# A change to a kernel

A Trainium2 kernel in Tile. Each change is traced through the code before it is run; then its result is given, and at the end why.

## The inputs

From the reference program:

~~~python
D_MODEL = 1024
BATCH = 1
SEQ = 512
DEPTH = 1
GM_WIDTH = D_MODEL // 2
GM_GROUPS = 8
GM_CHUNK = 128
DIL_PAIRS = ((128, 1), (512, 4), (2048, 16))
N_DIL = len(DIL_PAIRS)
HEADS_PER_GROUP = 8
HEAD_DIM = 64
ATT_WIDTH = HEADS_PER_GROUP * HEAD_DIM
N_ATT_HEADS = N_DIL * HEADS_PER_GROUP
ATT_BLOCK = 128
NEG_INF = -1e30
REL_BUCKETS = 32
REL_MAX_EXACT = 16
REL_MAX_DIST = 2048
N_EXPERTS = 32
TOP_K = 4
D_EXPERT = D_MODEL
SWIGLU_LIMIT = 7.0
SWIGLU_ALPHA = 1.702
MOE_BLOCK = 128
DN_ALPHA = (2 * DEPTH) ** 0.25
DN_BETA = (8 * DEPTH) ** -0.25
LN_EPS = 1e-5
UV_COLS = 2 * GM_WIDTH
QKV_COLS = N_DIL * 3 * ATT_WIDTH
GATE_COLS = 2 * D_MODEL
IN_COLS = UV_COLS + QKV_COLS + GATE_COLS
_first_inputs = first_inputs
_narrow_inputs = first_inputs
GRID_W = 64
CTX_LEN = 256
M_HEADS = 4
M_DH = 128
M_W = M_HEADS * M_DH
M_CHUNK = 128
CONV_W = 3
N_GATES = 4 * M_HEADS
A_HEADS = 8
A_KV = 2
A_REP = A_HEADS // A_KV
A_DH = 64
A_W = A_HEADS * A_DH
A_KVW = A_KV * A_DH
Q_BLOCK = 128
def setup_inputs(seed=0):
    out = dict(first_inputs(seed))
    for name, value in second_inputs(seed + 1).items():
        if name != "x":
            out[name + "_2"] = value
    return out
def setup_inputs(seed=0):
    import zlib
    import numpy as np
    out = dict(_drawn_inputs(seed))
    spreads = {}
    factors = {'conv_b_2': 64.0, 'mh_norm_w_2': 3.776}
    for name, (base, spread) in spreads.items():
        noise = np.random.default_rng([zlib.crc32(name.encode()), seed]).standard_normal(out[name].shape)
        drawn = base * np.exp(spread * noise) if base else spread * noise
        out[name] = __import__('jax').numpy.asarray(drawn.astype(out[name].dtype))
    for name, factor in factors.items():
        out[name] = (out[name] * factor).astype(out[name].dtype)
    return out
~~~

## The kernel

This version passes the check below. Parts that the changes do not touch are left out, as marked.

~~~python
import numpy as np
from contextlib import ExitStack
import concourse.bass as bass
import concourse.tile as tile
from concourse import mybir
F32 = mybir.dt.float32
F32R = mybir.dt.float32r
BF = mybir.dt.bfloat16
I32 = mybir.dt.int32
U32 = mybir.dt.uint32
AF = mybir.ActivationFunctionType
OP = mybir.AluOpType
AX = mybir.AxisListType
PSUM = bass.MemoryType.PSUM
DRAM = bass.MemoryType.DRAM
T = 512
D = 1024
NB = 4
# ... lines 19 to 25 left out
def rsqrt(E, v, n, iters=4, np_=128):
# ... lines 27 to 40 left out
def ln_stats(E, srcs, eps=1e-5, np_=128):
# ... lines 42 to 45 left out
        st = p.tile([128, len(pieces), 6], F32, tag=f"ln_st{len(pieces)}", name="ln_st", bufs=3)[0:np_]
# ... lines 47 to 51 left out
    return mv, rsqrt(E, v, n, np_=np_)
def split(E, hi, lo, src, lo_eng=None, hi_eng=None):
    (hi_eng or E.nc.scalar.copy)(hi, src)
    (lo_eng or E.nc.vector).tensor_tensor(lo, src, hi, OP.subtract)
def row_bcast(E, pool, col, name, add=0.0):
# ... lines 57 to 62 left out
        ps = E.ps.tile([128, 512], F32, tag="ps", name="ps")
# ... lines 64 to 72 left out
        raw = E.wraw.tile([128, 2, D], F32, tag="wraw", name="graw")
        raw2 = E.wraw.tile([128, 2, D], F32, tag="wraw", name="graw2")
# ... lines 75 to 81 left out
def load_split(E, src, lo_eng=None):
    nc = E.nc
    raw = E.wraw.tile([128, 2048], F32, tag="wraw", name="wraw")
    nc.sync.dma_start(raw, src)
    hi = E.whi.tile([128, 2048], F32R, tag="whi", name="whi")
    lo = E.whi.tile([128, 2048], F32R, tag="wlo", name="wlo")
    split(E, hi, lo, raw, lo_eng)
    return hi, lo
def mm3(E, ps, a, b, start, stop):
    mm = E.nc.tensor.matmul
    mm(ps, a[0], b[0], start=start, stop=False)
    mm(ps, a[0], b[1], start=False, stop=False)
    mm(ps, a[1], b[0], start=False, stop=stop)
def gemm_A(E, pieces, xh, xl, evac, kt=8):
    w = 2048 // kt
    for c, src in enumerate(pieces):
        hi, lo = load_split(E, src)
        hi = hi.rearrange("p (k n) -> p k n", k=kt)
        lo = lo.rearrange("p (k n) -> p k n", k=kt)
        for t in range(w // 128):
            ps = E.ps.tile([128, 512], F32, tag="ps", name="psA")
# ... lines 103 to 106 left out
def gemm_B(E, pieces, lhs, evac, kt=8, nb=NB):
    per = kt // 4
    for c in range(len(pieces) // per):
        pss = [E.ps.tile([128, 512], F32, tag="ps", name="psB") for _ in range(nb)]
        for q in range(per):
            hi, lo = load_split(E, pieces[c * per + q])
            hi = hi.rearrange("p (k n) -> p k n", k=4)
            lo = lo.rearrange("p (k n) -> p k n", k=4)
# ... lines 115 to 120 left out
def block1(E, a, x1_out):
    nc, tc = E.nc, E.tc
    with ExitStack() as ctx:
        ent = ctx.enter_context
        E.wraw = ent(tc.tile_pool(name="wraw", bufs=3))
        E.whi = ent(tc.tile_pool(name="whi", bufs=2))
        E.work = ent(tc.tile_pool(name="work1", bufs=2))
        ps = E.ps = ent(tc.tile_pool(name="ps1", bufs=8, space=PSUM))
        keep = ent(tc.tile_pool(name="keep1", bufs=1))
        dr = ent(tc.tile_pool(name="dr1", bufs=1, space=DRAM))
# ... lines 131 to 148 left out
            p = ps.tile([128, T], F32, tag="ps", name="pt")
            for b in range(NB):
                nc.tensor.transpose(p[:, b * 128:(b + 1) * 128], x[:, b, j * 128:(j + 1) * 128], E.ident)
            f = work.tile([128, T], F32, tag="hf", name="hf")
# ... lines 153 to 167 left out
        for hf in range(2):
            src = a["gm_b_s"]
# ... lines 170 to 173 left out
        gemm_B(E, [win[i] for i in range(0, 2)], lambda k, b: (hh[:, k, b * 128:b * 128 + 128], hl[:, k, b * 128:b * 128 + 128]), ev_v)
# ... lines 175 to 177 left out
        gemm_A(E, [win[i] for i in range(2, 4)], hh, hl, ev_u)
# ... lines 179 to 187 left out
        gemm_A(E, [win[i] for i in range(4, 8)], hh, hl, ev_ga)
# ... lines 189 to 191 left out
            p = ps.tile([128, NB, 128], F32, tag="ps", name="psg")
# ... lines 193 to 197 left out
            s = work.tile([128, NB, 128], F32, tag="hf", name="sg")
# ... lines 199 to 216 left out
        for g in range(3):
            kw = 256 if g == 0 else 128
            W = kw + 128
# ... lines 220 to 222 left out
            p = ps.tile([128, 512], F32, tag="ps", name="psb")
            nc.tensor.matmul(p[0:8, 0:256], rb[:, g * 8:g * 8 + 8], oh[:, g, :], start=True, stop=True)
            nd, top, st = ((129, 255, 1), (128, 127, 1), (32, 127, 4))[g]
# ... lines 226 to 228 left out
            src = bass.AP(scr.tensor, scr.offset + 127, [[W - 1, 128], [128 * W, 8], [1, kw]])
# ... lines 230 to 235 left out
        for g in range(3):
            base = 8 + 6 * g
# ... lines 238 to 246 left out
            def lhs(k, b):
# ... lines 248 to 253 left out
            for hp in range(4):
                po = ps.tile([128, 512], F32, tag="ps", name="po")
                for i in range(2):
                    h = 2 * hp + i
                    r = slice(64 * i, 64 * i + 64)
                    for u0, nu, nk in batches:
                        kw = nk * 128
                        S = ps.tile([128, nu, kw], F32, tag="ps", name="S")
                        for ui in range(nu):
                            u = u0 + ui
                            k0 = u * 128 + 128 - kw
# ... lines 265 to 268 left out
                        L = work.tile([128, nu, kw], F32, tag="L", name="L")
# ... lines 270 to 276 left out
                        pt = ps.tile([128, nu, nk, 128], F32, tag="ps", name="pt")
# ... lines 278 to 280 left out
                        PT = work.tile([128, nu, nk, 128], F32, tag="PT", name="PT")
# ... lines 282 to 290 left out
        late = tc.alloc_tile_pool(name="late1", bufs=1)
# ... lines 292 to 295 left out
                p = ps.tile([8, T], F32, tag="ps", name="pst")
# ... lines 297 to 315 left out
        bl = late.tile([128, 4, T], F32R, name="bl")
        for hp in range(4):
            for g in range(3):
                p = ps.tile([128, T], F32, tag="ps", name="pw")
# ... lines 320 to 323 left out
            split(E, bh[:, hp, :], bl[:, hp, :], OT[0][:, hp, :])
        gts = {}
        def ev_gb(t, p):
            gts[t] = late.tile([128, T], F32, tag="gt", name="gt", bufs=4)
            nc.scalar.activation(gts[t], p, AF.Sigmoid)
        def ev_b(t, p):
            gt = gts.pop(t)
            nc.vector.tensor_tensor(gt, gt, p, OP.mult)
            nc.gpsimd.tensor_tensor(mg[:, t, :], mg[:, t, :], gt, OP.add)
        for i in range(4):
            gemm_A(E, [win[26 + i]], hh, hl, lambda t, p: ev_gb(2 * i + t, p))
            if i % 2:
                gemm_A(E, [a["wbb"][i // 2]], bh, bl, lambda t, p: ev_b(4 * (i // 2) + t, p), kt=4)
        gemv(E, a["wada"], scb, mod, 16, 32, bada)
        late.release()
        apool.release()
        hpool.release()
        fin = ent(tc.tile_pool(name="fin1", bufs=1))
        mh = fin.tile([128, 8, T], F32R, name="mh")
        ml = fin.tile([128, 8, T], F32R, name="ml")
        for j in range(8):
            split(E, mh[:, j, :], ml[:, j, :], mg[:, j, :])
        E.work = fin
# ... lines 347 to 353 left out
        def ev_o(c, b, p):
            s = slice(c * 512, c * 512 + 512)
            t = work.tile([128, 512], F32, tag="hf", name="t")
            nc.vector.tensor_tensor(t, p, g1b[:, s], OP.mult)
            nc.vector.scalar_tensor_tensor(xr[:, b, s], xr[:, b, s], ALPHA, t, op0=OP.mult, op1=OP.add)
# ... lines 359 to 365 stand in the diff
    mod = E.mod
    with ExitStack() as ctx:
        ent = ctx.enter_context
        ps = E.ps = ent(tc.tile_pool(name="ps2", bufs=6, space=PSUM))
        pt = ent(tc.tile_pool(name="pt2", bufs=2, space=PSUM))
# ... lines 371 to 379 stand in the diff
        sh2b = row_bcast(E, pre, mod[:, 24:32], "sh2b")
        z = pre.tile([128, D], F32, name="z")
        nc.gpsimd.memset(z, 0.0)
        for b in range(NB):
            nc.scalar.dma_start(yd[b * 128:(b + 1) * 128, :], z)
        h2 = pre.tile([128, NB, D], F32, name="h2")
        h2T = pre.tile([128, 8, T], F32, name="h2T")
        wr = pre.tile([128, 8, 32], F32, name="wr")
        nc.scalar.dma_start(wr, a["wrouter"])
# ... lines 389 to 394 stand in the diff
            for hf in range(2):
                nc.scalar.dma_start(braw[32 * hf:32 * hf + 32, :], a["bexp"][:, m, :])
            nc.scalar.copy(btmp, braw)
            nc.vector.tensor_copy(ball[0:32, m, :], btmp[0:32, :])
# ... lines 399 to 404 stand in the diff
                for j in range(4):
                    nc.tensor.transpose(p[:, j, :], h2[:, b, (j4 * 4 + j) * 128:(j4 * 4 + j + 1) * 128], E.ident)
                nc.scalar.copy(h2T[:, j4 * 4:j4 * 4 + 4, b * 128:b * 128 + 128], p)
        A = pre.tile([128, NB, 64], F32, name="A")
        W = pre.tile([128, NB, 32], F32, name="W")
        for b in range(NB):
            p = ps.tile([128, 32], F32, tag="ps", name="pl")
# ... lines 412 to 423 left out
            nc.vector.tensor_scalar(e4, m8[:, 0:4], m8[:, 0:1], None, op0=OP.subtract)
            nc.scalar.activation(e4, e4, AF.Exp)
            nc.vector.tensor_reduce(s1[:, 0:1], e4, axis=AX.X, op=OP.add)
# ... lines 427 to 429 left out
            nc.vector.tensor_tensor(oh, E.iota[:, None, 0:32].to_broadcast([128, 4, 32]),
                                    f8[:, 0:4, None].to_broadcast([128, 4, 32]), OP.is_equal)
            nc.vector.tensor_reduce(A[:, b, 0:32], oh.rearrange("p j e -> p e j"), axis=AX.X, op=OP.add)
            nc.vector.tensor_copy(A[:, b, 32:64], A[:, b, 0:32])
            nc.vector.tensor_tensor(oh, oh, e4[:, :, None].to_broadcast([128, 4, 32]), OP.mult)
            nc.vector.tensor_reduce(W[:, b, :], oh.rearrange("p j e -> p e j"), axis=AX.X, op=OP.add)
# ... lines 436 to 442 stand in the diff
        p = ps.tile([128, 512], F32, tag="ps", name="pc2")
        for b in range(NB):
            nc.tensor.matmul(p[0:64, 0:1], A[:, b, :], E.ones[:, 0:1], start=(b == 0), stop=(b == NB - 1))
        nc.vector.tensor_copy(cs[:, 0:1], p[0:64, 0:1])
        nc.vector.scalar_tensor_tensor(cs[:, 1:2], cs[:, 0:1], 32.0, E.pidx32[0:64, :], op0=OP.mult, op1=OP.subtract)
# ... lines 448 to 454 stand in the diff
        p = ps.tile([128, 512], F32, tag="ps", name="po")
        nc.tensor.matmul(p[0:1, 0:32], E.pidx32[0:32, :], perm[0:32, :], start=True, stop=True)
        order = rt.tile([1, 32], I32, name="order")
        nc.vector.tensor_copy(order, p[0:1, 0:32])
        AT = pre.tile([32, 2, T], F32, name="AT")
        for i, src in enumerate((A, W)):
            p = ps.tile([32, T], F32, tag="ps", name="pat")
            for b in range(NB):
                nc.tensor.transpose(p[:, b * 128:b * 128 + 128], src[:, b, 0:32], E.ident)
            nc.vector.tensor_copy(AT[:, i, :], p)
        Ar = pre.tile([128, NB, 32], F32, name="Ar")
        Wr = rt.tile([128, NB, 32], F32, name="Wr")
        for i, dst in enumerate((Ar, Wr)):
            p = ps.tile([128, NB, 32], F32, tag="ps", name="par")
            for b in range(NB):
                nc.tensor.matmul(p[:, b, :], AT[:, i, b * 128:b * 128 + 128], perm[0:32, :], start=True, stop=True)
            nc.vector.tensor_copy(dst, p)
        posm = rt.tile([128, NB, 32], F32, name="posm")
        p = ps.tile([128, NB, 32], F32, tag="ps", name="pp")
        for b in range(NB):
            for c in range(b + 1):
                nc.tensor.matmul(p[:, b, :], E.triu1 if c == b else E.ones, Ar[:, c, :], start=(c == 0), stop=(c == b))
# ... lines 477 to 560 stand in the diff
            nc.sync.dma_start(pos, ovt[bass.DynSlice(it, 1)].rearrange("o p c -> p (o c)"))
            bc = wk.tile([64, 1], F32, tag="obc", name="obc", bufs=1)
            nc.sync.dma_start(bc, ovb[bass.DynSlice(it, 1)].rearrange("o p -> p o"))
            bcr = wk.tile([64, 1], F32R, tag="obcr", name="obcr", bufs=1)
            nc.vector.tensor_copy(bcr, bc)
# ... lines 566 to 574 stand in the diff
        lng = fin.tile([128, D], F32, name="lng2")
        lnb = fin.tile([128, D], F32, name="lnb2")
        nc.scalar.dma_start(lng, bcast_row(a["ln2_g"], D))
        nc.scalar.dma_start(lnb, bcast_row(a["ln2_b"], D))
# ... lines 579 to 610 stand in the diff
            k = 4 * hf + j
# ... lines 612 to 666 stand in the diff
    nc.scalar.dma_start(s2, bcast_row(a["c_2"], D))
    nc.scalar.activation(s2, s2, AF.Silu)
    sx = pool.tile([128, D], F32, name="sx2")
    nc.scalar.dma_start(sx, bcast_row(a["c_ctx_2"], D))
    nc.scalar.activation(sx, sx, AF.Silu)
    bm = pool.tile([128, 48], F32, name="bm2")
    nc.scalar.dma_start(bm, a["bmod2"])
    for c in range(12):
        raws = [E.wraw.tile([128, 2, D], F32, tag="wraw", name="graw") for _ in range(2)]
        for h in range(2):
            nc.sync.dma_start(raws[h], a["wmod2"][c, :, 2 * h:2 * h + 2, :])
        for i in range(4):
            for vec, dst in ((s2, E.mod2), (sx, E.modc)):
                if dst is E.modc and c >= 4:
# ... lines 681 to 689 left out
def transposed(E, src, nb, hh, hl, mul, add):
    nc = E.nc
    n = nb * 128
    for j in range(8):
        p = E.ps.tile([128, 512], F32, tag="ps", name="ptx")
        for b in range(nb):
            nc.tensor.transpose(p[:, b * 128:(b + 1) * 128], src[:, b, j * 128:(j + 1) * 128], E.ident)
        f = E.work.tile([128, 512], F32, tag="hf", name="hf")
        nc.vector.tensor_scalar(f[:, 0:n], p[:, 0:n], mul[:, j:j + 1], add[:, j:j + 1], op0=OP.mult, op1=OP.add)
        split(E, hh[:, j, :], hl[:, j, :], f[:, 0:n], lo_eng=nc.gpsimd)
def load_split_n(E, src, n):
    nc = E.nc
    raw = E.wraw.tile([128, 2048], F32, tag="wraw", name="wraw")
    nc.sync.dma_start(raw[:, 0:n], src)
    hi = E.whi.tile([128, 2048], F32R, tag="whi", name="whi")
    lo = E.whi.tile([128, 2048], F32R, tag="wlo", name="wlo")
    split(E, hi[:, 0:n], lo[:, 0:n], raw[:, 0:n])
    return hi, lo
def block2(E, a, x1):
    nc, tc = E.nc, E.tc
    with ExitStack() as ctx:
        ent = ctx.enter_context
        ps = E.ps = ent(tc.tile_pool(name="ps3", bufs=8, space=PSUM))
# ... lines 713 to 729 left out
        work = E.work = tc.alloc_tile_pool(name="work3", bufs=2)
        E.wraw = tc.alloc_tile_pool(name="wraw3", bufs=3)
# ... lines 732 to 734 left out
        E.whi = tc.alloc_tile_pool(name="whi3", bufs=2)
# ... lines 736 to 744 left out
        def conv(t, p, n, dst, scale=None):
# ... lines 746 to 752 left out
        def proj_A(pieces, sets):
            for c, src in enumerate(pieces):
                hi, lo = load_split(E, src)
                hi = hi.rearrange("p (k n) -> p k n", k=8)
                lo = lo.rearrange("p (k n) -> p k n", k=8)
                for t in range(2):
                    for xh, xl, n, ev in sets:
                        p = ps.tile([128, 512], F32, tag="ps", name="psA")
# ... lines 761 to 764 left out
        def proj_B(pieces, n, nb, evac):
            pss = [ps.tile([128, 512], F32, tag="ps", name="psB") for _ in range(nb)]
            for q in range(2):
                hi, lo = load_split_n(E, pieces[q], 4 * n)
                hi = hi[:, 0:4 * n].rearrange("p (k n) -> p k n", k=4)
                lo = lo[:, 0:4 * n].rearrange("p (k n) -> p k n", k=4)
# ... lines 771 to 798 left out
        E.work = tc.alloc_tile_pool(name="watt3", bufs=2)
# ... lines 800 to 804 left out
        E.wraw = tc.alloc_tile_pool(name="wraw3b", bufs=2)
        E.whi = tc.alloc_tile_pool(name="whi3b", bufs=2)
# ... lines 807 to 809 left out
            p = ps.tile([128, 512], F32, tag="ps", name="pm")
# ... lines 811 to 814 left out
        E.work = fin
# ... lines 816 to 831 left out
def mlstm(E, a, pool, qT, kT, v1, so, gt, hs):
    nc, ps, work = E.nc, E.ps, E.work
    L = 768
    GI = pool.tile([4, 2, L], F32, name="GI")
    GF = pool.tile([4, 2, L], F32, name="GF")
# ... lines 837 to 839 left out
            p = ps.tile([4, 512], F32, tag="ps", name="pg")
# ... lines 841 to 843 left out
    X = pool.tile([4, 2, L], F32, name="X")
    nc.vector.scalar_tensor_tensor(X, GF, -1.0, GF, op0=OP.mult, op1=OP.max)
    nc.scalar.activation(X, X, AF.Exp, scale=-1.0)
    nc.scalar.activation(X, X, AF.Ln, bias=1.0)
    nc.vector.scalar_tensor_tensor(GF, GF, 0.0, X, op0=OP.min, op1=OP.subtract)
# ... lines 849 to 855 left out
    al = pool.tile([4, 2, 6], F32, name="al")
# ... lines 857 to 859 left out
    for i in range(6):
        for d in range(2):
            c = steps[d][i] * 128
            lo, hi = c, c + 128
# ... lines 864 to 873 left out
    nc.scalar.activation(Bc, Bc, AF.Exp, scale=-1.0)
    WI = pool.tile([4, 2, 512], F32, name="WI")
    Wr = GF
# ... lines 877 to 890 left out
    p = ps.tile([128, 48], F32, tag="ps", name="pdc")
# ... lines 892 to 895 left out
    for qi, src in enumerate((GI, WI, Bc, Wr)):
        p = ps.tile([128, 2, 6, 4], F32, tag="ps", name="pcl")
# ... lines 898 to 910 left out
        p = ps.tile([128, 4, 128], F32, tag="ps", name="pkn")
# ... lines 912 to 916 left out
        p = ps.tile([128, 4, 128], F32, tag="ps", name="pS")
# ... lines 918 to 926 left out
                p = ps.tile([128, 4, 128], F32, tag="ps", name="pA")
# ... lines 928 to 936 left out
                    p1 = ps.tile([128, 2, 129], F32, tag="ps", name="p1")
                    p2 = ps.tile([128, 2, 129], F32, tag="ps", name="p2")
# ... lines 939 to 960 left out
                    p = ps.tile([128, 2, 129], F32, tag="ps", name="pU")
# ... lines 962 to 994 left out
    t = work.tile([128, 8, 2, 16], F32, tag="rt", name="rt")
# ... lines 996 to 1002 left out
    t2 = work.tile([128, 8, 2, 16], F32, tag="rt", name="rt2")
# ... lines 1004 to 1007 left out
    nc, ps, work = E.nc, E.ps, E.work
# ... lines 1009 to 1016 left out
    pk = [ps.tile([128, 512], F32, tag="ps", name="pk") for _ in range(2)]
# ... lines 1018 to 1029 left out
        p = ps.tile([128, 4, 128], F32, tag="ps", name="pq")
# ... lines 1031 to 1034 left out
        po = ps.tile([128, 512], F32, tag="ps", name="po")
# ... lines 1036 to 1038 left out
                s1 = ps.tile([128, 512], F32, tag="ps", name="s1")
                s2 = ps.tile([128, 512], F32, tag="ps", name="s2")
# ... lines 1041 to 1055 left out
                    pt = ps.tile([128, 4, 128], F32, tag="ps", name="pt")
# ... lines 1057 to 1091 left out
    pf = tk.tile([128, nh, 16], BF, tag="pf", name="pf")
# ... lines 1093 to 1117 left out
    nc.vector.tensor_reduce(gs, g, axis=AX.X, op=OP.add)
    nc.vector.reciprocal(gs, gs)
    nc.vector.tensor_tensor(g, g, gs[:, :, None].to_broadcast([128, nh, 16]), OP.mult)
def peer(E, a, x1, out):
    nc, tc = E.nc, E.tc
    mod = E.mod2
    with ExitStack() as ctx:
        ent = ctx.enter_context
        dr = ent(tc.tile_pool(name="dr4", bufs=1, space=DRAM))
        keep = ent(tc.tile_pool(name="keep4", bufs=1))
        ps = E.ps = tc.alloc_tile_pool(name="ps4", bufs=8, space=PSUM)
# ... lines 1129 to 1132 left out
        E.offs, E.iota16 = offb[:, 0:2], offb[:, 2:3]
# ... lines 1134 to 1140 left out
        xd = dr.tile([T, D], F32, name="xd")
        tk = ent(tc.tile_pool(name="tk4", bufs=1))
        e12 = tk.tile([128, NB, 2, 8, 16], F32, name="e12")
        gw = tk.tile([128, NB, 8, 16], F32, name="gw")
        pre = tc.alloc_tile_pool(name="pre4", bufs=1, side="right")
        E.work = pre
        E.wraw = tc.alloc_tile_pool(name="wraw4", bufs=2, side="right")
        E.whi = tc.alloc_tile_pool(name="whi4", bufs=2, side="right")
# ... lines 1149 to 1151 left out
        ix = pre.tile([128, NB, 16, 16], U32, name="ix")
        order = (2, 3, 1, 0)
# ... lines 1154 to 1156 left out
            p = ps.tile([128, 512], F32, tag="ps", name="ptx")
# ... lines 1158 to 1169 left out
                p = ps.tile([128, 512], F32, tag="ps", name="psA")
# ... lines 1171 to 1175 left out
                p = ps.tile([128, NB, 128], F32, tag="ps", name="psc")
# ... lines 1177 to 1264 left out
            p = ps.tile([128, 4, 128], F32, tag="ps", name="pT")
# ... lines 1266 to 1272 left out
                    p = ps.tile([128, 4, 128], F32, tag="ps", name="pG")
# ... lines 1274 to 1288 left out
        ps = E.ps = ent(tc.tile_pool(name="ps5", bufs=2, space=PSUM))
        psy = ent(tc.tile_pool(name="psy4", bufs=1, space=PSUM))
        dn = tc.alloc_tile_pool(name="dn4", bufs=2, side="right")
        E.wraw = tc.alloc_tile_pool(name="wraw5", bufs=3, side="right")
        E.whi = tc.alloc_tile_pool(name="whi5", bufs=3, side="right")
        Gv = G.rearrange("t a c -> t (a c)")
        y = [[psy.tile([128, 512], F32, name=f"y{b}{n}") for n in range(2)] for b in range(3)]
        NC = 32
# ... lines 1297 to 1300 left out
        def v_part(c, cT, n, b):
            if b == 0:
                vw[n] = load_split5(E, a["pv"][c, n], 2 + n)
            hi, lo = vw[n]
            for i in range(4):
                st, sp = c == 0 and i == 0, c == NC - 1 and i == 3
# ... lines 1307 to 1311 left out
        def s_part(c, w, b):
            pS = ps.tile([128, 512], F32, tag="ps", name="pS")
            for k in range(8):
                hi, lo = w[k // 4][0][:, k % 4, :], w[k // 4][1][:, k % 4, :]
# ... lines 1316 to 1333 left out
            p = ps.tile([128, 4, m], F32, tag="ps", name="pc")
# ... lines 1335 to 1378 left out
def load_split5(E, src, i):
    nc = E.nc
    raw = E.wraw.tile([128, 2048], F32, tag="wraw", name="wraw")
    nc.sync.dma_start(raw, src)
    hi = E.whi.tile([128, 2048], F32R, tag="whi", name="whi")
    lo = E.whi.tile([128, 2048], F32R, tag="wlo", name="wlo")
    split(E, hi, lo, raw, lo_eng=nc.vector if i == 0 else nc.gpsimd)
# ... lines 1386 to 1397 left out
def constants():
# ... lines 1399 to 1406 left out
    s4 = np.zeros((4, 4, 128), np.float32)
# ... lines 1408 to 1419 left out
    pos = np.stack([t // 64, t % 64], 2).astype(np.float32)
# ... lines 1421 to 1450 left out
def prep(inp):
# ... lines 1452 to 1479 left out
    for hf in range(2):
        for q in range(2):
            for c, w in ((4 * hf + q, wg), (4 * hf + 2 + q, wu), (8 + 2 * hf + q, wd)):
                we[:, c] = w[:, q, :, :, hf, :].transpose(0, 2, 1, 3)
    o["wexp"] = we.reshape(32, 12, 128, 2048)
# ... lines 1485 to 1504 left out
    o["pu"] = np.stack(piece_B(f["peer_u_2"][0].T, 0, 16384)).reshape(32, 2, 128, 2048)
# ... lines 1506 to 1512 left out
def setup(E, ctx, a):
    nc, tc = E.nc, E.tc
    ent = ctx.enter_context
    E.const = ent(tc.tile_pool(name="const", bufs=1))
    E.small = ent(tc.tile_pool(name="small", bufs=2))
    E.ident = E.const.tile([128, 128], F32, name="ident")
    nc.scalar.dma_start(E.ident, a["c_ident"])
    E.ones = E.const.tile([128, 128], F32, name="ones")
    nc.gpsimd.memset(E.ones, 1.0)
    E.magic = E.const.tile([128, 1], I32, name="magic")
    nc.gpsimd.memset(E.magic, 0x5f3759e0)
    for n, sh in (("triu1", [128, 128]), ("iota", [128, 512]), ("pidx32", [128, 1]), ("caps", [32, 1]),
                  ("tokid", [128, NB, 2])):
        load_const(E, a, E.const, n, sh)
# ... lines 1527 to 1542 stand in the diff
    arrs = prep(inputs)
    nc = _bacc.Bacc("TRN2", target_bir_lowering=False, num_devices=1)
    aps = {}
# ... lines 1546 to 1555 left out
~~~

## The check

Each version is built for the chip and then run in the instruction-level simulator with its race detector on. The run must end, and the outputs must be finite and agree with the reference within bounds. A version can fail by a data race, a semaphore race, a deadlock, NaN or inf, wrong values, a read of memory that it has not written, or a refusal by the build. The simulator fills memory that was never written with NaN and refuses most reads of bytes that still belong to an earlier tile. Tile gives a tile its slot at its first write; tiles of one tag take their slots in the order in which the code first writes them, while other ready work may be reordered; a deadlock over slots is found when the kernel is built.

## Change 1, to the kernel above

~~~diff
--- before.py
+++ after.py
@@ -359,7 +359,7 @@
         gemm_B(E, [a["wout"][i] for i in range(4)], lambda k, b: (mh[:, k, b * 128:b * 128 + 128], ml[:, k, b * 128:b * 128 + 128]), ev_o)
         for b in range(NB):
             ln_apply(E, x1_out[:, b, :], xr[:, b, :], lng, lnb)
-CAPS = [384, 256, 256] + [128] * 29
+CAPS = [384, 192, 192] + [128] * 9 + [64] * 20
 NOV = 64
 def moe(E, a, x1):
     nc, tc = E.nc, E.tc
@@ -371,9 +371,10 @@
         dr = ent(tc.tile_pool(name="dr2", bufs=1, space=DRAM))
         rt = ent(tc.tile_pool(name="rt2", bufs=1))
         E.wraw = ent(tc.tile_pool(name="wraw2", bufs=4))
-        E.whi = ent(tc.tile_pool(name="whi2", bufs=3))
+        E.whi = ent(tc.tile_pool(name="whi2", bufs=4))
         h2d = dr.tile([T, D], F32, name="h2d")
         yd = dr.tile([T, D], F32, name="yd")
+        xd = dr.tile([T, D], F32, name="xd2")
         pre = tc.alloc_tile_pool(name="pre2", bufs=1)
         E.work = pre
         sc2b = row_bcast(E, pre, mod[:, 32:40], "sc2b", add=1.0)
@@ -389,6 +390,8 @@
         br = pre.tile([128, 32], F32, name="br")
         nc.scalar.dma_start(br, bcast_row(a["b_router"], 32))
         ball = rt.tile([64, 3, D], F32R, name="ball")
+        fold = rt.tile([128, 64], F32, name="fold")
+        nc.vector.tensor_tensor(fold, E.ident[:, 0:64], E.ident[:, 64:128], OP.add)
         for m in range(3):
             braw = pre.tile([64, D], F32, tag="braw", name="braw", bufs=2)
             btmp = pre.tile([64, D], F32R, tag="btmp", name="btmp", bufs=2)
@@ -399,6 +402,7 @@
             nc.vector.tensor_tensor(ball[32:64, m, :], braw[32:64, :], btmp[32:64, :], OP.subtract)
         for b in range(NB):
             ln_apply(E, h2[:, b, :], x1[:, b, :], sc2b, sh2b)
+            nc.scalar.dma_start(xd[b * 128:(b + 1) * 128, :], x1[:, b, :])
             nc.scalar.dma_start(h2d[b * 128:(b + 1) * 128, :], h2[:, b, :])
             for j4 in range(2):
                 p = ps.tile([128, 4, 128], F32, tag="ps", name="p")
@@ -436,7 +440,7 @@
         p = ps.tile([128, 512], F32, tag="ps", name="pc")
         for b in range(NB):
             nc.tensor.matmul(p[0:64, 0:32], E.ones[:, 0:64], A[:, b, 0:32], start=(b == 0), stop=(b == NB - 1))
-        cs = pre.tile([64, 8], F32, name="cs")
+        cs = rt.tile([64, 8], F32, name="cs")
         key = pre.tile([64, 32], F32, name="key")
         nc.vector.tensor_scalar(key, p[0:64, 0:32], 32.0, None, op0=OP.mult)
         nc.vector.tensor_tensor(key, key, E.iota[0:64, 0:32], OP.subtract)
@@ -448,7 +452,7 @@
         gt = pre.tile([64, 32], F32, name="gt")
         nc.vector.tensor_scalar(gt, key, cs[:, 1:2], None, op0=OP.is_gt)
         nc.vector.tensor_reduce(cs[:, 2:3], gt, axis=AX.X, op=OP.add)
-        perm = pre.tile([64, 32], F32, name="perm")
+        perm = rt.tile([64, 32], F32, name="perm")
         nc.vector.tensor_scalar(perm, E.iota[0:64, 0:32], cs[:, 2:3], None, op0=OP.is_equal)
         permr = rt.tile([64, 32], F32R, name="permr")
         nc.vector.tensor_copy(permr, perm)
@@ -477,84 +481,95 @@
         nc.vector.scalar_tensor_tensor(posm.rearrange("p a b -> p (a b)"), p.rearrange("p a b -> p (a b)"), 1.0,
                                        Ar.rearrange("p a b -> p (a b)"), op0=OP.add, op1=OP.mult)
         nc.vector.tensor_scalar(posm, posm, -1.0, None, op0=OP.add)
-        p = ps.tile([128, 512], F32, tag="ps", name="pn")
-        nc.tensor.matmul(p[0:32, 0:1], perm[0:32, :], cs[0:32, 0:1], start=True, stop=True)
-        oc = pre.tile([32, 8], F32, name="oc")
-        nc.vector.tensor_tensor(oc[:, 0:1], p[0:32, 0:1], E.caps, OP.subtract)
-        o4 = pre.tile([32, 4], F32, name="o4")
-        nc.vector.tensor_tensor(o4, oc[:, 0:1].to_broadcast([32, 4]), E.iota[0:32, 0:512:128], OP.is_gt)
-        nc.vector.tensor_reduce(oc[:, 1:2], o4, axis=AX.X, op=OP.add)
-        p = ps.tile([128, 512], F32, tag="ps", name="pn2")
-        nc.tensor.matmul(p[0:32, 0:1], E.triu1[0:32, 0:32], oc[:, 1:2], start=True, stop=True)
-        nc.vector.tensor_copy(oc[:, 2:3], p[0:32, 0:1])
-        nc.vector.tensor_tensor(oc[:, 3:4], oc[:, 2:3], oc[:, 1:2], OP.add)
-        p = ps.tile([128, 512], F32, tag="ps", name="pn3")
-        nc.tensor.matmul(p[0:1, 0:1], E.ones[0:32, 0:1], oc[:, 1:2], start=True, stop=True)
-        nov = rt.tile([1, 1], I32, name="nov")
-        nc.vector.tensor_copy(nov, p[0:1, 0:1])
-        osel = pre.tile([32, NOV], F32, name="osel")
-        otmp = pre.tile([32, NOV], F32, name="otmp")
-        nc.vector.tensor_scalar(osel, E.iota[0:32, 0:NOV], oc[:, 2:3], None, op0=OP.is_ge)
-        nc.vector.tensor_scalar(otmp, E.iota[0:32, 0:NOV], oc[:, 3:4], None, op0=OP.is_lt)
-        nc.vector.tensor_tensor(osel, osel, otmp, OP.mult)
-        nc.vector.tensor_scalar(otmp, E.iota[0:32, 0:NOV], oc[:, 2:3], 128.0, op0=OP.subtract, op1=OP.mult)
-        nc.vector.tensor_scalar(otmp, otmp, E.caps, -1.0, op0=OP.add, op1=OP.mult)
-        nc.vector.tensor_tensor(otmp, otmp, osel, OP.mult)
-        PT = pre.tile([32, 2, T], F32, name="PT")
-        for i, src in enumerate((posm, Wr)):
-            p = ps.tile([32, T], F32, tag="ps", name="ppt")
-            for b in range(NB):
-                nc.tensor.transpose(p[:, b * 128:b * 128 + 128], src[:, b, :], E.ident)
-            nc.vector.tensor_copy(PT[:, i, :], p)
-        ovt = dr.tile([NOV, 128, 8], F32, name="ovt")
-        ovs = pre.tile([128, NOV, 8], F32, name="ovs")
-        for i in range(2):
-            for b in range(NB):
-                p = ps.tile([128, NOV], F32, tag="ps", name="pov")
-                nc.tensor.matmul(p, PT[:, i, b * 128:b * 128 + 128], osel, start=True, stop=(i == 1))
-                if i == 0:
-                    nc.tensor.matmul(p, E.ones[0:32, :], otmp, start=False, stop=True)
-                nc.vector.tensor_copy(ovs[:, :, 4 * i + b], p)
-        nc.scalar.dma_start(ovt.rearrange("n p c -> p n c"), ovs)
-        p = ps.tile([64, 128], F32, tag="ps", name="ppm")
-        nc.tensor.transpose(p[0:32, 0:64], perm, E.ident[0:64, 0:64])
-        permT = pre.tile([32, 64], F32, name="permT")
-        nc.vector.tensor_copy(permT, p[0:32, 0:64])
-        p = ps.tile([64, 512], F32, tag="ps", name="pbs")
-        nc.tensor.matmul(p[:, 0:NOV], permT, osel, start=True, stop=True)
-        bsel = pre.tile([64, NOV], F32, name="bsel")
-        nc.vector.tensor_copy(bsel, p[:, 0:NOV])
-        ovb = dr.tile([NOV, 64], F32, name="ovb")
-        nc.scalar.dma_start(ovb.rearrange("n p -> p n"), bsel)
-        p = ps.tile([64, 512], F32, tag="ps", name="pbe")
-        nc.tensor.matmul(p[0:1, 0:NOV], E.pidx32[0:32, :], bsel[0:32, :], start=True, stop=True)
-        oe = pre.tile([1, NOV], I32, name="oe")
-        nc.vector.tensor_copy(oe, p[0:1, 0:NOV])
-        ove = dr.tile([NOV, 1], I32, name="ove")
-        nc.scalar.dma_start(ove.rearrange("n o -> o n"), oe)
         pre.release()
+        E.xpool.release()
         wk = tc.alloc_tile_pool(name="wk2", bufs=2)
         E.work = wk
         env = Env()
-        env.__dict__.update(ps=ps, pt=pt, wk=wk, h2d=h2d, yd=yd, ball=ball)
-        front = {}
-        blocks = [(r, j) for r in range(32) for j in range(CAPS[r] // 128)]
-        def do_front(i):
-            r, j = blocks[i]
-            front[i] = moe_front(E, env, posm[:, :, r], Wr[:, :, r], 128 * j)
-        for i in range(2):
-            do_front(i)
-        nxt = 2
-        i = 0
-        for r in range(32):
-            n = CAPS[r] // 128
-            while nxt < min(i + n + 1, len(blocks)):
-                do_front(nxt)
-                nxt += 1
-            rv = nc.sync.value_load(order[0:1, r:r + 1], min_val=0, max_val=31)
-            moe_expert(E, env, lambda c: a["wexp"][bass.DynSlice(rv, 1), c].rearrange("o p n -> p (o n)"),
-                       [front.pop(i + q) for q in range(n)], permr[:, r:r + 1])
-            i += n
+        env.__dict__.update(ps=ps, pt=pt, wk=wk, h2d=h2d, yd=yd, ball=ball, fold=fold, piece=0)
+        ovt = dr.tile([NOV, 128, 8], F32, name="ovt")
+        ovb = dr.tile([NOV, 64], F32, name="ovb")
+        ove = dr.tile([NOV, 1], I32, name="ove")
+        nov = rt.tile([1, 1], I32, name="nov")
+        def overflow():
+            p = pt.tile([128, 512], F32, tag="pt", name="pn")
+            nc.tensor.matmul(p[0:32, 0:1], perm[0:32, :], cs[0:32, 0:1], start=True, stop=True)
+            oc = rt.tile([32, 8], F32, name="oc")
+            nc.vector.tensor_tensor(oc[:, 0:1], p[0:32, 0:1], E.caps, OP.subtract)
+            o4 = rt.tile([32, 4], F32, name="o4")
+            nc.vector.tensor_tensor(o4, oc[:, 0:1].to_broadcast([32, 4]), E.iota[0:32, 0:512:128], OP.is_gt)
+            nc.vector.tensor_reduce(oc[:, 1:2], o4, axis=AX.X, op=OP.add)
+            p = pt.tile([128, 512], F32, tag="pt", name="pn2")
+            nc.tensor.matmul(p[0:32, 0:1], E.triu1[0:32, 0:32], oc[:, 1:2], start=True, stop=True)
+            nc.vector.tensor_copy(oc[:, 2:3], p[0:32, 0:1])
+            nc.vector.tensor_tensor(oc[:, 3:4], oc[:, 2:3], oc[:, 1:2], OP.add)
+            p = pt.tile([128, 512], F32, tag="pt", name="pn3")
+            nc.tensor.matmul(p[0:1, 0:1], E.ones[0:32, 0:1], oc[:, 1:2], start=True, stop=True)
+            nc.vector.tensor_copy(nov, p[0:1, 0:1])
+            osel = rt.tile([32, NOV], F32, name="osel")
+            otmp = rt.tile([32, NOV], F32, name="otmp")
+            nc.vector.tensor_scalar(osel, E.iota[0:32, 0:NOV], oc[:, 2:3], None, op0=OP.is_ge)
+            nc.vector.tensor_scalar(otmp, E.iota[0:32, 0:NOV], oc[:, 3:4], None, op0=OP.is_lt)
+            nc.vector.tensor_tensor(osel, osel, otmp, OP.mult)
+            nc.vector.tensor_scalar(otmp, E.iota[0:32, 0:NOV], oc[:, 2:3], 128.0, op0=OP.subtract, op1=OP.mult)
+            nc.vector.tensor_scalar(otmp, otmp, E.caps, -1.0, op0=OP.add, op1=OP.mult)
+            nc.vector.tensor_tensor(otmp, otmp, osel, OP.mult)
+            PT = wk.tile([128, D], F32, tag="xg", name="PT")[0:32].rearrange("p (a b) -> p a b", a=2)
+            for i, src in enumerate((posm, Wr)):
+                p = pt.tile([32, T], F32, tag="pt", name="ppt")
+                for b in range(NB):
+                    nc.tensor.transpose(p[:, b * 128:b * 128 + 128], src[:, b, :], E.ident)
+                nc.vector.tensor_copy(PT[:, i, :], p)
+            ovs = wk.tile([128, D], F32, tag="xg", name="ovs")[:, 0:8 * NOV].rearrange("p (n c) -> p n c", c=8)
+            for i in range(2):
+                for b in range(NB):
+                    p = pt.tile([128, NOV], F32, tag="pt", name="pov")
+                    nc.tensor.matmul(p, PT[:, i, b * 128:b * 128 + 128], osel, start=True, stop=(i == 1))
+                    if i == 0:
+                        nc.tensor.matmul(p, E.ones[0:32, :], otmp, start=False, stop=True)
+                    nc.vector.tensor_copy(ovs[:, :, 4 * i + b], p)
+            nc.scalar.dma_start(ovt.rearrange("n p c -> p n c"), ovs)
+            p = pt.tile([64, 128], F32, tag="pt", name="ppm")
+            nc.tensor.transpose(p[0:32, 0:64], perm, E.ident[0:64, 0:64])
+            permT = rt.tile([32, 64], F32, name="permT")
+            nc.vector.tensor_copy(permT, p[0:32, 0:64])
+            p = pt.tile([64, 512], F32, tag="pt", name="pbs")
+            nc.tensor.matmul(p[:, 0:NOV], permT, osel, start=True, stop=True)
+            bsel = rt.tile([64, NOV], F32, name="bsel")
+            nc.vector.tensor_copy(bsel, p[:, 0:NOV])
+            nc.scalar.dma_start(ovb.rearrange("n p -> p n"), bsel)
+            p = pt.tile([64, 512], F32, tag="pt", name="pbe")
+            nc.tensor.matmul(p[0:1, 0:NOV], E.pidx32[0:32, :], bsel[0:32, :], start=True, stop=True)
+            oe = rt.tile([1, NOV], I32, name="oe")
+            nc.vector.tensor_copy(oe, p[0:1, 0:NOV])
+            nc.scalar.dma_start(ove.rearrange("n o -> o n"), oe)
+        def blocks(cap):
+            return [(i, min(128, cap - i)) for i in range(0, cap, 128)]
+        def stream(st, ranks, ahead):
+            fronts = lambda r: [moe_front(E, env, st, posm[:, :, r], Wr[:, :, r], i, n) for i, n in blocks(CAPS[r])]
+            fr = fronts(ranks[0])
+            for j, r in enumerate(ranks):
+                rv = nc.sync.value_load(order[0:1, r:r + 1], min_val=0, max_val=31)
+                nxt = None
+                for q, _ in enumerate(moe_expert(E, env, st, lambda c: a["wexp"][bass.DynSlice(rv, 1), c].rearrange("o p (k n) -> p (o k) n", k=4),
+                                                 fr, permr[:, r:r + 1])):
+                    if q == ahead and j + 1 < len(ranks):
+                        nxt = fronts(ranks[j + 1])
+                    yield
+                fr = nxt
+        nbig = sum(c > 64 for c in CAPS)
+        big, small = stream("", range(nbig), 8), stream("s", range(nbig, 32), 5)
+        per = [5] * 12 + [2] * 24 + [1.22] * 1000
+        owed = 0.0
+        for k, _ in enumerate(big):
+            owed += per[k]
+            while owed >= 1:
+                next(small, None)
+                owed -= 1
+            if k == 12:
+                overflow()
+        for _ in small:
+            pass
         nv = nc.values_load(nov[0:1, 0:1], min_val=0, max_val=NOV)
         with tc.For_i(0, nv, 1) as it:
             pos = wk.tile([128, 8], F32, tag="opos", name="opos", bufs=1)
@@ -566,9 +581,12 @@
             oe1 = wk.tile([1, 1], I32, tag="oe1", name="oe1", bufs=1)
             nc.sync.dma_start(oe1, ove[bass.DynSlice(it, 1)])
             rv = nc.sync.value_load(oe1[0:1, 0:1], min_val=0, max_val=31)
-            f = moe_front(E, env, pos[:, 0:4], pos[:, 4:8], 0)
-            moe_expert(E, env, lambda c: a["wexp"][bass.DynSlice(rv, 1), c].rearrange("o p n -> p (o n)"), [f], bcr)
+            f = moe_front(E, env, "", pos[:, 0:4], pos[:, 4:8], 0)
+            for _ in moe_expert(E, env, "", lambda c: a["wexp"][bass.DynSlice(rv, 1), c].rearrange("o p (k n) -> p (o k) n", k=4),
+                                [f], bcr):
+                pass
         wk.release()
+        x1 = new_x1(E)
         fin = tc.alloc_tile_pool(name="fin2", bufs=1)
         E.work = fin
         g2b = row_bcast(E, fin, mod[:, 40:48], "g2b")
@@ -579,32 +597,42 @@
         for b in range(NB):
             y = fin.tile([128, D], F32, tag="y", name="y", bufs=2)
             nc.scalar.dma_start(y, yd[b * 128:(b + 1) * 128, :])
+            nc.sync.dma_start(x1[:, b, :], xd[b * 128:(b + 1) * 128, :])
             nc.vector.tensor_tensor(y, y, g2b, OP.mult)
             nc.vector.scalar_tensor_tensor(y, x1[:, b, :], ALPHA, y, op0=OP.mult, op1=OP.add)
             ln_apply(E, x1[:, b, :], y, lng, lnb)
         fin.release()
-def moe_front(E, env, pos, w, base):
+    return x1
+def moe_front(E, env, st, pos, w, base, n=128):
     nc, wk = E.nc, env.wk
     sel = wk.tile([128, NB, 128], F32, tag="sel", name="sel", bufs=1)
-    nc.vector.tensor_tensor(sel, E.iota[:, None, base:base + 128].to_broadcast([128, NB, 128]),
-                            pos[:, :, None].to_broadcast([128, NB, 128]), OP.is_equal)
+    for i in range(128 // n):
+        nc.vector.tensor_tensor(sel[:, :, i * n:i * n + n], E.iota[:, None, base:base + n].to_broadcast([128, NB, n]),
+                                pos[:, :, None].to_broadcast([128, NB, n]), OP.is_equal)
     p = env.pt.tile([128, 8], F32, tag="pt", name="pm")
     for b in range(NB):
         nc.tensor.matmul(p[:, 0:2], sel[:, b, :], E.tokid[:, b, :], start=(b == 0), stop=(b == NB - 1))
     for b in range(NB):
         nc.tensor.matmul(p[:, 2:3], sel[:, b, :], w[:, b:b + 1], start=(b == 0), stop=(b == NB - 1))
-    m = wk.tile([128, 4], F32, tag="m", name="m", bufs=4)
+    m = wk.tile([128, 4], F32, tag="m" + st, name="m", bufs=4)
     nc.vector.tensor_copy(m[:, 0:3], p[:, 0:3])
-    ix = wk.tile([128, 2], I32, tag="ix", name="ix", bufs=4)
+    ix = wk.tile([128, 2], I32, tag="ix" + st, name="ix", bufs=4)
     nc.vector.tensor_copy(ix[:, 0:1], m[:, 0:1])
     nc.vector.scalar_tensor_tensor(ix[:, 1:2], m[:, 1:2], -4096.0, m[:, 0:1], op0=OP.mult, op1=OP.add)
-    sx = wk.tile([128, 1], I32, tag="sx", name="sx", bufs=4)
+    sx = wk.tile([128, 1], I32, tag="sx" + st, name="sx", bufs=4)
     nc.vector.tensor_scalar(sx, ix[:, 1:2], 4096.0, None, op0=OP.add)
-    xg = wk.tile([128, D], F32, tag="xg", name="xg", bufs=2)
-    nc.gpsimd.indirect_dma_start(out=xg, out_offset=None, in_=env.h2d,
-                                 in_offset=bass.IndirectOffsetOnAxis(ap=ix[:, 0:1], axis=0))
-    xh = wk.tile([128, 8, 128], F32R, tag="xh", name="xh", bufs=4)
-    xl = wk.tile([128, 8, 128], F32R, tag="xl", name="xl", bufs=4)
+    xg = wk.tile([128, D], F32, tag="xg", name="xg")
+    nc.gpsimd.indirect_dma_start(out=xg[0:n], out_offset=None, in_=env.h2d,
+                                 in_offset=bass.IndirectOffsetOnAxis(ap=ix[0:n, 0:1], axis=0))
+    if n == 64:
+        xp = wk.tile([128, 8, 2, 64], F32R, tag="xp" + st, name="xp", bufs=2 if st else 1)
+        q = env.pt.tile([128, 8, 64], F32, tag="pt", name="px")
+        for k in range(8):
+            nc.tensor.transpose(q[:, k, :], xg[0:64, k * 128:k * 128 + 128], E.ident[0:64, 0:64])
+        split(E, xp[:, :, 0, :], xp[:, :, 1, :], q)
+        return xp, None, sx, m
+    xh = wk.tile([128, 8, 128], F32R, tag="xh", name="xh", bufs=3)
+    xl = wk.tile([128, 8, 128], F32R, tag="xl", name="xl", bufs=3)
     for hf in range(2):
         q = env.pt.tile([128, 4, 128], F32, tag="pt", name="px")
         for j in range(4):
@@ -612,55 +640,102 @@
             nc.tensor.transpose(q[:, j, :], xg[:, k * 128:k * 128 + 128], E.ident)
         split(E, xh[:, 4 * hf:4 * hf + 4, :], xl[:, 4 * hf:4 * hf + 4, :], q)
     return xh, xl, sx, m
-def moe_expert(E, env, src, fr, bsel):
+def moe_expert(E, env, st, src, fr, bsel):
     nc, wk, ps = E.nc, env.wk, env.ps
     n = len(fr)
     bl = bsel.to_broadcast([64, 128])
-    def product(lhs, c, m, hf):
-        out = [ps.tile([128, 512], F32, tag="ps", name="pe") for _ in range(n)]
+    packed = [f[1] is None for f in fr]
+    def product(lhs, c, m, hf, out):
         for i in range(n):
-            nc.tensor.matmul(out[i], bl, env.ball[:, m, hf * 512:hf * 512 + 512], start=True, stop=False)
+            out.append(ps.tile([128, 512], F32, tag="ps" + st, name="pe", bufs=2 if st else 4))
+        def half(i, hi, lo, k0):
+            for k2 in range(2):
+                k = k0 + k2
+                if packed[i]:
+                    l = lhs[i][0][:, k].rearrange("p a b -> p (a b)")
+                    nc.tensor.matmul(out[i], l, hi[:, k2, :], start=(k == 0), stop=False)
+                    nc.tensor.matmul(out[i], l, lo[:, k2, :], start=False, stop=(k == 7))
+                else:
+                    mm3(E, out[i], (lhs[i][0][:, k, :], lhs[i][1][:, k, :]), (hi[:, k2, :], lo[:, k2, :]), k == 0, k == 7)
+                if k == 0:
+                    r = 64 if packed[i] else 128
+                    nc.tensor.matmul(out[i][0:r], bl[:, 0:r], env.ball[:, m, hf * 512:hf * 512 + 512],
+                                     start=False, stop=False)
         for q in range(2):
-            hi, lo = load_split(E, src(c + q))
-            hi = hi.rearrange("p (k n) -> p k n", k=4)
-            lo = lo.rearrange("p (k n) -> p k n", k=4)
-            for i in range(n):
-                for k4 in range(4):
-                    k = 4 * q + k4
-                    mm3(E, out[i], (lhs[i][0][:, k, :], lhs[i][1][:, k, :]), (hi[:, k4, :], lo[:, k4, :]),
-                        False, k == 7)
-        return out
+            raw = E.wraw.tile([128, 4, 512], F32, tag="wraw", name="wraw")
+            nc.sync.dma_start(raw, src(c + q))
+            for h2 in range(2):
+                hi = E.whi.tile([128, 2, 512], F32R, tag="whi", name="whi")
+                lo = E.whi.tile([128, 2, 512], F32R, tag="wlo", name="wlo")
+                env.piece += 1
+                split(E, hi, lo, raw[:, 2 * h2:2 * h2 + 2, :], nc.gpsimd if env.piece % 3 == 0 else None)
+                for i in range(n):
+                    half(i, hi, lo, 4 * q + 2 * h2)
+            if q == 0:
+                yield
+    def folded(p):
+        raw = wk.tile([128, 512], F32, tag="raw", name="raw")
+        nc.scalar.copy(raw, p)
+        q = env.pt.tile([128, 4, 64], F32, tag="pt", name="pf")
+        for j in range(4):
+            nc.tensor.matmul(q[:, j, :], raw[:, j * 128:j * 128 + 128], env.fold, start=True, stop=True)
+        return q.rearrange("p a b -> p (a b)")
     acts = []
     for i in range(n):
-        acts.append((wk.tile([128, 8, 128], F32R, tag="ah", name="ah", bufs=3),
-                     wk.tile([128, 8, 128], F32R, tag="al", name="al", bufs=3)))
+        if packed[i]:
+            acts.append((wk.tile([128, 8, 2, 64], F32R, tag="ap" + st, name="ap", bufs=1),))
+        else:
+            acts.append((wk.tile([128, 8, 128], F32R, tag="ah", name="ah", bufs=3),
+                         wk.tile([128, 8, 128], F32R, tag="al", name="al", bufs=3)))
     for hf in range(2):
-        pg = product(fr, 4 * hf, 0, hf)
+        pg = []
+        yield from product(fr, 4 * hf, 0, hf, pg)
         gs = []
         for i in range(n):
-            g = wk.tile([128, 512], F32, tag="g", name="g", bufs=3)
-            nc.vector.tensor_scalar(g, pg[i], 7.0, None, op0=OP.min)
+            w = 256 if packed[i] else 512
+            g = wk.tile([128, w], F32, tag=f"g{w}" + st, name="g", bufs=3 if w == 512 else 1)
+            nc.vector.tensor_scalar(g, folded(pg[i]) if packed[i] else pg[i], 7.0, None, op0=OP.min)
             s = wk.tile([128, 512], F32, tag="s", name="s", bufs=1)
-            nc.scalar.activation(s, g, AF.Sigmoid, scale=1.702)
-            nc.gpsimd.tensor_tensor(g, g, s, OP.mult)
+            nc.scalar.activation(s[:, 0:w], g, AF.Sigmoid, scale=1.702)
+            nc.gpsimd.tensor_tensor(g, g, s[:, 0:w], OP.mult)
             gs.append(g)
-        pu = product(fr, 4 * hf + 2, 1, hf)
+        yield
+        pu = []
+        yield from product(fr, 4 * hf + 2, 1, hf, pu)
         for i in range(n):
-            u = wk.tile([128, 512], F32, tag="u", name="u", bufs=2)
-            nc.vector.tensor_scalar(u, pu[i], 7.0, -7.0, op0=OP.min, op1=OP.max)
+            w = 256 if packed[i] else 512
+            u = wk.tile([128, 512], F32, tag="u", name="u", bufs=2)[:, 0:w]
+            nc.vector.tensor_scalar(u, folded(pu[i]) if packed[i] else pu[i], 7.0, -7.0, op0=OP.min, op1=OP.max)
             nc.vector.scalar_tensor_tensor(u, u, 1.0, gs[i], op0=OP.add, op1=OP.mult)
-            q = env.pt.tile([128, 4, 128], F32, tag="pt", name="pa")
-            for j in range(4):
-                nc.tensor.transpose(q[:, j, :], u[:, j * 128:j * 128 + 128], E.ident)
-            split(E, acts[i][0][:, 4 * hf:4 * hf + 4, :], acts[i][1][:, 4 * hf:4 * hf + 4, :], q)
-    ys = [wk.tile([128, D], F32, tag="ys", name="ys", bufs=3) for _ in range(n)]
+            s4 = slice(4 * hf, 4 * hf + 4)
+            if packed[i]:
+                split(E, acts[i][0][:, s4, 0, :], acts[i][0][:, s4, 1, :], u.rearrange("p (a b) -> p a b", a=4))
+            else:
+                q = env.pt.tile([128, 4, 128], F32, tag="pt", name="pa")
+                for j in range(4):
+                    nc.tensor.transpose(q[:, j, :], u[:, j * 128:j * 128 + 128], E.ident)
+                split(E, acts[i][0][:, s4, :], acts[i][1][:, s4, :], q)
+        yield
+    ys = [wk.tile([128, D], F32, tag="ys" + st, name="ys", bufs=2 if st else 3) for _ in range(n)]
     for hf in range(2):
-        pd = product(acts, 8 + 2 * hf, 2, hf)
+        pd = []
+        yield from product(acts, 8 + 2 * hf, 2, hf, pd)
         for i in range(n):
-            nc.scalar.activation(ys[i][:, hf * 512:hf * 512 + 512], pd[i], AF.Copy, scale=fr[i][3][:, 2:3])
+            s = slice(hf * 512, hf * 512 + 512)
+            wt = fr[i][3]
+            if packed[i]:
+                t = wk.tile([64, 512], F32, tag="t", name="t", bufs=1)
+                nc.scalar.activation(t, pd[i][64:128], AF.Copy, scale=wt[64:128, 2:3])
+                nc.vector.scalar_tensor_tensor(ys[i][0:64, s], pd[i][0:64], wt[0:64, 2:3], t, op0=OP.mult, op1=OP.add)
+            else:
+                nc.scalar.activation(ys[i][:, s], pd[i], AF.Copy, scale=wt[:, 2:3])
+        if hf == 0:
+            yield
     for i in range(n):
-        nc.gpsimd.indirect_dma_start(out=env.yd, out_offset=bass.IndirectOffsetOnAxis(ap=fr[i][2][:, 0:1], axis=0),
-                                     in_=ys[i], in_offset=None, bounds_check=T - 1, oob_is_err=False, compute_op=OP.add)
+        r = 64 if packed[i] else 128
+        nc.gpsimd.indirect_dma_start(out=env.yd, out_offset=bass.IndirectOffsetOnAxis(ap=fr[i][2][0:r, 0:1], axis=0),
+                                     in_=ys[i][0:r], in_offset=None, bounds_check=T - 1, oob_is_err=False, compute_op=OP.add)
+    yield
 def mod2_gemv(E, a, pool):
     nc = E.nc
     s2 = pool.tile([128, D], F32, name="s2")
@@ -1527,16 +1602,20 @@
     E.mod = E.const.tile([128, 48], F32, name="mod")
     E.mod2 = E.const.tile([128, 48], F32, name="mod2")
     E.modc = E.const.tile([128, 16], F32, name="modc")
+def new_x1(E):
+    E.xpool = E.tc.alloc_tile_pool(name="x1p", bufs=1, side="right")
+    return E.xpool.tile([128, NB, D], F32, name="x1")
 def body(tc, a, out):
     with ExitStack() as ctx:
         E = Env()
         E.nc, E.tc = tc.nc, tc
         setup(E, ctx, a)
-        x1 = E.const.tile([128, NB, D], F32, name="x1")
+        x1 = new_x1(E)
         block1(E, a, x1)
-        moe(E, a, x1)
+        x1 = moe(E, a, x1)
         block2(E, a, x1)
         peer(E, a, x1, out)
+        E.xpool.release()
 def kernel(**inputs):
     import concourse.bacc as _bacc
     from concourse.bass_utils import run_bass_kernel_spmd as _run
~~~

### Trace

1. Hunks in order.
- `CAPS` becomes `[384, 192, 192] + [128]*9 + [64]*20`.
- `whi2` goes to 4 bufs, and a DRAM tile `xd2` is added.
- `fold` is added; x1 is copied to `xd`.
- `cs` and `perm` move to `rt`.
- The overflow tables move into `overflow()`, using `pt`, `rt` and `wk` tiles.
- Two interleaved generators, `big` and `small`, replace the loop over ranks.
- The `For_i` body takes the new signatures, and x1 is reloaded from `xd`.
- `moe_front` gains n=64 with `xp`. The tags `m`, `ix` and `sx` get the suffix `st`, with bufs=4 kept.
- `moe_expert` becomes a generator with half pieces, a packed path, and tags `ps` (4) and `pss` (2).
- x1 moves to a right-side pool `x1p`.

2. Does the 64-row path compute the same product? `sel` is filled twice, so rows 64..127 of `m` repeat rows 0..63. `xp[:, k]` flattens to 128 stationary columns, hi then lo. `out` rows 0..63 hold hi·(wh+wl) and rows 64..127 hold lo·(wh+wl). `fold` is `ident[:, 0:64] + ident[:, 64:128]`, so `raw.T @ fold` adds row t to row 64+t and transposes. The bias goes to `out[0:64]` only and is therefore added once. It is issued after the `k == 0` matmul, which has start, so it accumulates on set bits. The arithmetic closes.

3. Are the packed down operands legal? `t` is a ScalarE read of PSUM partitions 64..127 written to SBUF partitions 0..63. The next VectorE instruction has one PSUM tensor `pd[0:64]`, one SBUF tensor `t` and a pointer scalar, within the Trainium skill's PSUM page limit of one PSUM tensor input. `q` in the packed front is 8×64×4 = 2048 bytes, one bank. The GpSimd splits read and write SBUF only.

4. Who writes the moved data? `xd` is written per b by `nc.scalar.dma_start(xd[...], x1[:, b, :])` before `E.xpool.release()`, and read into the new x1 before its first use. `cs` and `perm` are written before `overflow()` and now live in `rt`, which survives `pre.release()`. `ovt`, `ovb`, `ove` and `nov` are written by `overflow()` at k=12, before `values_load`. These close.

5. PSUM: `ps2` has bufs=6 by default for tag `ps`, and the new lines give the same tag bufs=4 and `pss` 2. With `pt` at 2 that is 4+2+2 = 8 banks if the later count rules, 10 if 6 stays reserved. How the builder settles two counts for one tag is not stated; this stays open and cannot carry the verdict.

6. Yields of `moe_expert`: each hf gives one inside the gate product, one after it, one inside the up product and one after it, so q=0..7 for both. Down gives q=8 (inside hf 0), q=9, q=10 (inside hf 1) and q=11. That is 12 in all. In `big`, `ahead` is 8: the next rank's fronts are emitted at q=8, after all reads of the current `fr` inputs by gate and up. So `xp` with one slot and `xh` with three are free of the old rank by then in program order.

7. What of `m`, which outlives gate and up? Rank 0 has 384/128 = 3 blocks, so three tiles of tag `"m" + ""`. Rank 1 has 192: blocks (0,128) and (128,64), two more tiles. The tag has `bufs=4`. Before the change, `while nxt < min(i + n + 1, ...)` kept 3+1 = 4 live. Now the fifth, rank 1's second, needs a release from rank 0. The last reader of rank 0's first `m` is `scale=wt[:, 2:3]` for hf=1 of down, which stands after q=10. Is that only a delay, or can that reader be held back by the fifth front?

8. What the fifth front holds: its `pm` takes a `pt` slot and cannot give it up until `nc.vector.tensor_copy(m[:, 0:3], p[:, 0:3])` runs. The next `pt` tile in code order is that front's `px`. It needs `xg`, gathered by `ix`, computed from the same `m`. Tiles of one tag are first written in code order, so every later `pt` tile waits for this `px`, the `pf` and `px` tiles of `small` included.

9. What stands between this and rank 0's last down? `per` is 5 for k=0..11. After k=7, 40 small steps are done: three experts (36) and four steps of the fourth. The fronts at q=8 are emitted before big's yield k=8; then follow five small steps each for k=8, 9 and 10, fifteen in all, before rank 0's final down piece and the activations.

10. Those small steps: steps 41..48 are q=4..11 of the fourth small expert, and 49..55 are q=0..6 of the fifth. At q=5 `folded(pg[i])` must write a `pf`, blocked by step 8. Its `scalar.copy` into `raw` may run, freeing a `pss` bank. The up product likewise ends in a `raw`, the second of two slots. `u` and the second half of `ap` are then never written.

11. The fourth small expert's down: the matmuls for k=4..7 read `ap` slices `s4` of hf=1, unwritten. Its hf 0 holds two `whi`/`wlo` pieces (k 4-5 and 6-7), and hf 1 holds two more. Its pieces for k=0..3 can pass, since `pd` takes the two `pss` banks. That is 2+2 = 4 pieces held, and `whi2` has bufs=4. Steps 49 and 50 then load gate pieces of the fifth small expert, for which no `whi` slot is left; their `xp` also needs a blocked `px`.

12. Rank 0's down hf=1 pieces come after steps 49 and 50 in code order on the same tags `whi` and `wlo`. They cannot be written first. The loop closes: fifth `m` → rank 0's hf=1 activation → its `whi` pieces → small's pieces → small's `ap` → `pf` → the `px` of the fifth front → fifth `m`. Could reordering of other work break it? Each link is a data dependency, a wait for a slot that a tile still in use holds, or the first-write order of one tag, none of which reordering changes.

13. Remaining places. Tags `ms` and `sxs` need two tiles at most. `overflow()` comes at k=12, after the loop above. The adds into `yd` from both streams are issued by GpSimd on one tracked tile, which Tile orders. No fault shows there.

14. Weighing: the slot cycle at rank 0 → rank 1 depends on counts alone and is met while the schedule is built, whatever the data. The PSUM count in step 5 is the other possible stop, but it rests on unprinted builder behaviour. The forecast is a deadlock over slots, found by the build.

Verdict before the run: it deadlocks (chance of passing: 8 in 100).

### Result

The version was refused by the build.

~~~text
AssertionError: In a pool, same tags must have the same bufs, align_bytes and offset, but bufs 4 != 6 or align_bytes 32 != 32 or offset None != None for ps
  line 564, in moe: for k, _ in enumerate(big):
  line 554, in stream: for q, _ in enumerate(moe_expert(E, env, st, lambda c: a["wexp"][bass.DynSlice(rv, 1), c].rearrange("o p (k n) -> p (o k) n", k=4),
  line 692, in moe_expert: yield from product(fr, 4 * hf, 0, hf, pg)
  line 650, in product: out.append(ps.tile([128, 512], F32, tag="ps" + st, name="pe", bufs=2 if st else 4))
~~~

## Trying a fix

The build compares the counts of tag `ps` in one pool. The 6 is the default of pool `ps2`, taken by tiles such as `pl` and `pc`; the 4 is the big stream's in `product`, where `bufs=2 if st else 4` was added. Step 5 saw both counts but left open how they settle: the build refuses them. One count must rule the tag, and `ps`, `pss` and `pt` must fit in 8 banks. Six would give 6+2+2 = 10, so the pool's default becomes 4: 4+2+2 = 8. A miscount of another kind stands in `moe_front`, as step 7 found for `m`: three blocks of rank 0 and two of rank 1 overlap, against 4 slots. `sx` lives still longer, up to the scatter. Both get 5.

~~~diff
--- before.py
+++ after.py
@@ -367,5 +367,5 @@
     with ExitStack() as ctx:
         ent = ctx.enter_context
-        ps = E.ps = ent(tc.tile_pool(name="ps2", bufs=6, space=PSUM))
+        ps = E.ps = ent(tc.tile_pool(name="ps2", bufs=4, space=PSUM))
         pt = ent(tc.tile_pool(name="pt2", bufs=2, space=PSUM))
         dr = ent(tc.tile_pool(name="dr2", bufs=1, space=DRAM))
@@ -615,10 +615,10 @@
     for b in range(NB):
         nc.tensor.matmul(p[:, 2:3], sel[:, b, :], w[:, b:b + 1], start=(b == 0), stop=(b == NB - 1))
-    m = wk.tile([128, 4], F32, tag="m" + st, name="m", bufs=4)
+    m = wk.tile([128, 4], F32, tag="m" + st, name="m", bufs=5)
     nc.vector.tensor_copy(m[:, 0:3], p[:, 0:3])
     ix = wk.tile([128, 2], I32, tag="ix" + st, name="ix", bufs=4)
     nc.vector.tensor_copy(ix[:, 0:1], m[:, 0:1])
     nc.vector.scalar_tensor_tensor(ix[:, 1:2], m[:, 1:2], -4096.0, m[:, 0:1], op0=OP.mult, op1=OP.add)
-    sx = wk.tile([128, 1], I32, tag="sx" + st, name="sx", bufs=4)
+    sx = wk.tile([128, 1], I32, tag="sx" + st, name="sx", bufs=5)
     nc.vector.tensor_scalar(sx, ix[:, 1:2], 4096.0, None, op0=OP.add)
     xg = wk.tile([128, D], F32, tag="xg", name="xg")
~~~

Every `ps` tile of the pool now has count 4, and the PSUM total is exactly 8 banks. `product` holds at most three big tiles and one small one, so the slots suffice. With five `m` and `sx` slots, rank 1's second front no longer waits for a reader that stands after it in the code. The added slots take little SBUF, but the total is already large, and later stages have not yet been built. Those leave some risk. Chance of passing: 77 in 100.

The patched version passed the check.

The run confirms that with one count for `ps` the version builds and passes; it was not run on a chip. The first hunk cures the fault, and the big stream keeps its four slots. The routing code gives up two of its six `ps` banks. The 5 slots for `m` and `sx` were not tested alone, so the cycle of steps 7 to 12 is not proven.

## Why change 1 failed

Within one pool, tiles of one tag must have the same bufs (the message asks the same of align_bytes and offset), and a tile call without the bufs argument takes the pool's default. The passing kernel kept to this because `product` named no count either, so every `ps` tile had the default, and `pt` filled the other two banks. The suffix `st` separates only the small stream; for the big stream it is empty and the tag stays the old one.

On a chip. The build refuses this version, so no program exists and nothing reaches a chip.

On a chip. The build refuses this version, so no program exists and nothing reaches a chip.

The trace in hindsight. Step 5 went wrong. It saw the exact pair, then left it open and said it "cannot carry the verdict". It assumed that one of two counts might silently rule. Two of the three readings were bad: a refused mismatch, or 10 banks against the 8 that the Trainium skill's PSUM page gives. Only with the later count ruling would the banks have fit. Step 14 repeated the error: it set this stop aside as "unprinted builder behaviour" and forecast a deadlock, so the verdict has the right outcome, a refusal by the build, with the wrong cause.

Steps 7 to 12 describe a slot cycle over `m` that the build never reached: the assertion comes at the first `product` of rank 0, before any front of rank 1. The count behind it, 3 + 2 = 5 live tiles against `bufs=4`, is right, and the patched version has 5 for `m` and `sx`, so the shortage is gone there. No run had the shortage without the mismatch, so the cycle itself is neither shown nor refuted. `ix` passed with its 4: its last reader is its own front's gather, so it is not part of the shortage.

To carry over. When a change adds an explicit bufs to a tile call, compare it with every other request for that tag in the same pool, the pool's default included. Two different counts are refused at build, before any later slot cycle matters.
